# A change to a kernel

A Trainium2 kernel in raw Bass. Each change is traced through the code before it is run; then its result is given, and at the end why.

## The inputs

From the reference program:

~~~python
D_MODEL = 1024
BATCH = 1
SEQ = 512
DEPTH = 2
GRID_W = 64
CTX_LEN = 256
N_AB = (DEPTH + 1) // 2
N_C = DEPTH // 2
A_HEADS = 8
A_KV_HEADS = 2
A_HEAD_DIM = 64
A_WIDTH = A_HEADS * A_HEAD_DIM
A_KV_WIDTH = A_KV_HEADS * A_HEAD_DIM
WINDOW = 128
Q_BLOCK = WINDOW
ROPE_BASE = 10000.0
B_WIDTH = D_MODEL // 2
CONV_W = 3
AB_IN_WIDTH = 2 * A_WIDTH + 2 * A_KV_WIDTH + 4 * B_WIDTH
AB_OUT_WIDTH = A_WIDTH + B_WIDTH
C_HEADS = 8
C_KEY_DIM = 128
C_VAL_DIM = D_MODEL // C_HEADS
C_F_WIDTH = C_HEADS * C_KEY_DIM
C_I_WIDTH = C_HEADS * C_VAL_DIM
C_IN_WIDTH = 3 * C_F_WIDTH + 2 * C_I_WIDTH
CHUNK = 32
DEEPNORM_ALPHA = (2 * DEPTH) ** 0.25
DEEPNORM_BETA = (8 * DEPTH) ** -0.25
LN_EPS = 1e-5
RMS_EPS = 1e-6
N_EVEN = (DEPTH + 1) // 2
N_ODD = DEPTH // 2
HEAD_DIM = 64
ATT_HEADS = D_MODEL // (2 * HEAD_DIM)
ATT_WIDTH = ATT_HEADS * HEAD_DIM
ROPE_DIM = HEAD_DIM // 4
ROPE_THETA = 500000.0
DILATED_BRANCHES = ((128, 1), (512, 4), (2048, 16))
ATT_BLOCK = 128
NEG_INF = -1e30
def setup_inputs(seed=0):
    out = dict(first_inputs(seed))
    for name, value in second_inputs(seed + 1).items():
        if name != "x":
            out[name + "_2"] = value
    return out
def setup_inputs(seed=0):
    import zlib
    import numpy as np
    out = dict(_drawn_inputs(seed))
    spreads = {}
    factors = {'ctx': 3.771,
     'sink_ab': 64.0,
     'gnorm_c': 6.724,
     's5_a_re_2': 200.0,
     'rg_conv_b_2': 3.287,
     'rg_b_r_2': 62.602,
     'rg_b_i_2': 26.327,
     's5_a_im_2': 30.32,
     's5_log_dt_2': 36.08,
     's5_b_re_2': 42.248,
     's5_b_im_2': 40.176,
     's5_c_re_2': 41.632,
     's5_c_im_2': 40.872}
    for name, (base, spread) in spreads.items():
        noise = np.random.default_rng([zlib.crc32(name.encode()), seed]).standard_normal(out[name].shape)
        drawn = base * np.exp(spread * noise) if base else spread * noise
        out[name] = __import__('jax').numpy.asarray(drawn.astype(out[name].dtype))
    for name, factor in factors.items():
        out[name] = (out[name] * factor).astype(out[name].dtype)
    return out
~~~

## The kernel

This version passes the check below. Parts that the changes do not touch are left out, as marked.

~~~python
from contextlib import ExitStack
import numpy as np
import concourse.bass as bass
from concourse import mybir
F32 = mybir.dt.float32
U32 = mybir.dt.uint32
I32 = mybir.dt.int32
ALU = mybir.AluOpType
ACT = mybir.ActivationFunctionType
AX = mybir.AxisListType
P = 128
D = 1024
KD = D // P
L = 512
LC = 256
TL = L // P
TC = LC // P
LT = L + LC
HEADS = 8
DH = 64
AW = HEADS * DH
# ... lines 22 to 27 left out
WC = 256
WSLOTS = 3
HH = 2
LEVELS = (64, 32, 16, 8, 4, 2, 1)
# ... lines 32 to 40 stand in the diff
        at += n
    return out, at
def make_tables():
    lay, width = table_layout()
    t = np.zeros((P, width), np.float32)
    def put(name, a):
        t[:, lay[name][0]:lay[name][1]] = a
# ... lines 48 to 54 stand in the diff
    for qt in range(TL):
        q = qt * P + i[:, None]
        k = np.arange((qt + 1) * P)[None, :]
# ... lines 58 to 88 left out
    c0 = lay["cols"][0]
# ... lines 90 to 97 left out
def program(nc, a, out, stop=99):
    lay, tw = table_layout()
    ctx = ExitStack()
    with ctx:
        sems = {}
        def sem(name):
            if name not in sems:
                sems[name] = ctx.enter_context(nc.semaphore(name))
            return sems[name]
# ... lines 107 to 113 left out
        def view(at, *dims, name="part"):
            made_views[0] += 1
            t = nc.alloc_sbuf_tensor_at(f"{name}{made_views[0]}", [P, *dims], F32, offset=base + 4 * at)
            return t[(slice(None),) * (1 + len(dims))]
        TAB = view(take_words(tw), tw, name="tables")
        def tab(name, lo=0, hi=None):
            s, e = lay[name]
            return TAB[:, s + lo:(e if hi is None else s + hi)]
        IDENT, ONES = tab("ident"), tab("ones")
        VEC = view(take_words(256), 256, name="vectors")
        MOD = view(take_words(96), 2, 24, 2, name="mods")
        SM = view(take_words(512), 512, name="small")
        bc_at = take_words(2 * D)
# ... lines 127 to 129 left out
        x_at = take_words(6 * D)
        X = view(x_at, 6, D, name="resid")
        ht_at = take_words(KD * LT)
        HT = view(ht_at, KD, LT, name="acts")
        wr_at = take_words(WSLOTS * KD * WC)
        WR = view(wr_at, WSLOTS, KD, WC, name="weights_raw")
        hi_at = take_words(2 * KD * WC)
# ... lines 137 to 139 left out
        obank = [ctx.enter_context(nc.psum_tensor(f"obank{i}", [P, 512], F32)) for i in range(2)]
# ... lines 141 to 147 stand in the diff
        released = []
        w = work
        AQ = view(w, 4, LT, name="a_q")
        AKV = view(w + 3072, 2, LT, name="a_kv")
        AY = view(w + 4608, KD, LT, name="a_y")
        AGA, AGB = AY[:, 0:4, :], AY[:, 4:8, :]
        AU = view(w + 10752, 4, LT + 4, name="a_u")
        AVT = view(w + 13840, 6, P, name="a_v")
        APB = view(w + 14608, 2, 640, name="a_probs")
# ... lines 157 to 169 stand in the diff
        two_of = lambda flat, at, step: flat[:, at:at + 2 * step].rearrange("p (x t) -> p x t", x=2)
        HK, HP = [[two_of(flat, 0, LT) for flat in both] for both in (hk, hp)]
        HK_SIDES = [[two_of(flat, 0, LT + h)[:, :, 0:L] for h in LEVELS] for flat in hk]
        HP_REFS = [[two_of(flat, h - 1, LT + 1)[:, :, 0:L - h:2 * h] for h in LEVELS] for flat in hp]
        HW = [view(w + 12288 + 1024 * b, HH, L, name="h_w") for b in range(2)]
# ... lines 175 to 185 stand in the diff
        assert w + 20480 <= 53100, free
        STEPS = [(hb, j) for hb in range(HEADS // HH) for j in range(HH)]
        LAST = len(STEPS) - 1
        G_UNITS = [("g", c, part) for c in range(4) for part in range(2)]
        products = {}
        def c_slots(st):
            hb, j = STEPS[st]
            units = [("z", st + 1, part) for part in range(3)] if st + 1 < len(STEPS) else []
            if hb + 1 < HEADS // HH:
                units += [("iq"[j == 0], hb + 1, part) for part in range(2 if j == 0 else 3)]
            else:
# ... lines 197 to 203 stand in the diff
            return [halves[at[i]:at[i + 1]] for i in range(8)]
# ... lines 205 to 251 left out
        def parts(name, at, *dims):
            return nc.alloc_sbuf_tensor_at(name, [P, *dims], mybir.dt.float32r, offset=base + 4 * at)
        W_HI = parts("weights_hi", hi_at, 2, KD, WC)
# ... lines 255 to 260 stand in the diff
        OWN_HI = {"y10.0": Y1_HI[0], "y10.1": Y1_HI[1], "y11.0": Y1_HI[2], "y11.1": Y1_HI[1]}
        E_HI, E_LO = parts("e_out_hi", w + 11264, KD, L), parts("e_out_lo", w + 16384, KD, L)
        EW_HI = parts("e_weights_hi", ht_at + 4096, KD, WC)
        R_HI, R_LO = parts("r_out_hi", w + 16416, KD, L), parts("r_out_lo", w, KD, L)
# ... lines 265 to 267 left out
        HALVES = ((0, 6), (6, KF // 2))
# ... lines 269 to 274 left out
        splits = []
# ... lines 276 to 282 left out
        def wide(v):
            return v.rearrange("p k (h n) -> p (k h n)", h=1).rearrange("p (k n) -> p k n", k=4)
# ... lines 285 to 287 left out
        split_chunks = []
# ... lines 289 to 306 left out
        def read_of(label):
            _, e, k = units[label]
            return emptied[e], k
        def product_filled(unit):
            return sem("products_filled"), products[unit] + 1
        def product_emptied(unit):
            return sem("products_emptied"), products[unit] + 1
# ... lines 314 to 332 left out
        V_D, V_RCW, V_RCB, V_BR, V_BI, V_LAM = 128, 132, 164, 172, 180, 188
# ... lines 334 to 345 left out
        def cols(wap, c0, n=WC, k0=0, kt=KD):
# ... lines 347 to 364 left out
        for unit in Y_UNITS[:-3]:
# ... lines 366 to 378 left out
        for u, unit in enumerate(a_woven):
# ... lines 380 to 432 left out
        def _(pe):
            def take(label, engine):
# ... lines 435 to 438 left out
                by_engine[engine] += 1
# ... lines 440 to 452 stand in the diff
                last.then_inc(wused, 1)
                released.append((wused, 1 + sum(x is wused for x, _ in released)))
            def gemm_f(name, wt, c0, n, ctx_on, eng, lat_on=True, pieces=None, lhs=None, rhs=HT):
                wv = chunk(pieces or cols(wt, c0, n))
# ... lines 457 to 473 left out
            def split_chunk(name, pieces, kt=KD, by="a"):
                chunk(pieces, kt)
# ... lines 476 to 487 stand in the diff
                    pe.wait_ge(sem("w_lo_v"), by_v)
                else:
                    pe.wait_ge(sem("w_lo"), len(splits) - by_v)
                return w_hi, w_lo
# ... lines 492 to 497 left out
            def out_wide(name, wt, yh, yl, tiles_ready=None, rows_ready=None, before=None, c0=0):
                for c in range(c0, 2):
                    pair = []
                    for ci in range(2):
                        rows = wt[ci * 512:(ci + 1) * 512, c * 512:(c + 1) * 512].rearrange("(k p) n -> p k n", p=P)
                        hi, lo = (wide(v) for v in split_chunk(f"{name}{c}.{ci}", [(None, 4, rows)], KD))
                        by_rows = rows_ready and c == 0
                        for t, ks in ([(t, (k,)) for k in range(4) for t in range(TL)] if by_rows else
# ... lines 506 to 514 left out
                            o, ts = pair[t // 2][:, t % 2 * 512:(t % 2 + 1) * 512], slice(t * P, (t + 1) * P)
# ... lines 516 to 630 left out
            def mod_next(s):
                if s:
                    mod_turn(*MODS[s - 1])
                mod_rows(*MODS[s])
# ... lines 635 to 682 left out
            pe.wait_ge(sem("tables_in"), 16)
# ... lines 684 to 706 left out
            pe.wait_ge(sem("tables_in"), 32)
# ... lines 708 to 744 left out
            def between(unit):
# ... lines 746 to 763 left out
                ms = slice(m * P, (m + 1) * P)
# ... lines 765 to 776 left out
            for c in range(4):
                hi, lo = split_chunk(f"yc0.{c}", head_rows(c))
# ... lines 779 to 785 left out
            for t in range(TL):
                pe.wait_ge(sem("x1_ready"), t + 1)
# ... lines 788 to 793 left out
            pe.wait_ge(*read_of("h1.2"))
            pe.wait_ge(*read_of("h1.3"))
            wc = a["w_in_c"][0]
            C_COLS = {"q": 0, "i": 3072, "g": 4096}
            def c_pieces(kind, key):
                if kind == "z":
                    return [(d * P, P, wc[:, 1024 * (1 + d) + key * P:1024 * (1 + d) + (key + 1) * P]
# ... lines 801 to 841 stand in the diff
                W = HW[(7 * st + i) % 2]
                for c in range(TL):
                    cs = slice(c * P, (c + 1) * P)
# ... lines 845 to 851 left out
            def inside(st, whole):
                hb, j = STEPS[st]
                I_ = HI[hb % 2]
                pe.wait_ge(*read_of(f"lv{st}.6"))
# ... lines 856 to 862 left out
            def s5_rows():
# ... lines 864 to 866 left out
                pe.transpose(ps[:, 0:64], SROW[0:64, :], IDENT[0:64, 0:64]).then_inc(filled, 1)
            def turn_heads(hb, ps):
                pe.wait_ge(sem("c_y"), hb + 1)
# ... lines 870 to 876 stand in the diff
            for t in (4, 5):
# ... lines 878 to 892 stand in the diff
                Q_, I_ = HQ[q], HI[q]
                slots = c_slots(st)
                def between(i):
                    for kind, key, part, half in slots[i]:
# ... lines 897 to 907 left out
                    gate_row(1, 0)
# ... lines 909 to 915 stand in the diff
                    for j in js:
# ... lines 917 to 921 left out
                pe.wait_ge(*product_emptied(("q", hb, 1)))
# ... lines 923 to 1155 left out
            for nm, wt in (("r", a["rg_w_r_2"][0]), ("i", a["rg_w_i_2"][0])):
                wv = chunk([(0, WC, wt.rearrange("h (k p) j -> p (h k) j", p=P))])
# ... lines 1158 to 1168 left out
            out_wide("om", a["od_w_out_2"][0], R_HI, lambda y, ts: R_LO[:, y, ts], rows_ready=lambda y: (sem("rg_out_lo"), y + 1))
# ... lines 1170 to 1173 left out
        def _(sp):
            sp.dma_start(TAB[:, 0:TAB_FIRST], a["tables"][:, 0:TAB_FIRST]).then_inc(sem("tables_in"), 16)
            for c0, rows, n in ROWS:
                r = c0 % P
                sp.dma_start(VR[r:r + n, c0 // P, :], rows).then_inc(sem("rows_in"), 16)
            sp.dma_start(X[:, 0:TL, :], a["x"][0].rearrange("(t p) n -> p t n", p=P)).then_inc(sem("x_in"), 16)
# ... lines 1180 to 1195 stand in the diff
            link = ch_.link
            def pair(label, dst, c, ctx_, func=ACT.Copy):
                n, t0 = (LC, L) if ctx_ else (L, 0)
# ... lines 1199 to 1201 left out
            def hi_upto(name):
                while made["a"] <= split_no[name]:
                    i = made["a"]
                    made["a"] += 1
                    slot, kt, w_hi, loaded, count_, by, done, _ = splits[i]
# ... lines 1207 to 1247 left out
            def mod_next(s):
                if s:
                    mod_columns(*MODS[s - 1])
                mod_row_copy(*MODS[s])
# ... lines 1252 to 1374 left out
            def take_product(unit):
                kind, k, part = unit
                act.wait_ge(*product_filled(unit))
                ps = product_bank(unit)
                two = ps[:, :].rearrange("p (t c) -> p t c", t=2)
                if kind == "z" and part < 2:
                    ins = act.activation(HZ[k % 2][:, part, 0:L], ps[:, 0:L], ACT.Copy)
                elif kind == "z":
                    ins = act.activation(HZ[k % 2][:, :, L:LT], two, ACT.Copy)
                elif kind == "q":
                    ins = act.activation(HQ[k % 2][:, part, :], ps[:, 0:L], ACT.Silu)
                elif kind == "i":
                    ins = act.activation(HI[k % 2][:, 2 * part:2 * part + 2, :], two, ACT.Copy)
                else:
                    if unit == G_UNITS[0]:
                        act.wait_ge(sem("hg_w"), 7 * (LAST - 1))
# ... lines 1391 to 1396 stand in the diff
                act.activation(t[:, :, :], t[:, :, :], ACT.Exp, scale=-1.0).then_inc(sem("hg_small"), 1)
# ... lines 1398 to 1402 left out
            def keys(st):
                if st >= 2:
                    act.wait_ge(sem("hg_w"), 7 * (st - 1))
                act.wait_ge(*product_emptied(("z", st, 2)))
                act.activation(HK[st % 2][:, :, :], HZ[st % 2][:, :, :], ACT.Sigmoid, scale=-1.0).then_inc(sem("hg_k"), 1)
            def state_factors(st):
                b = st % 2
                act.wait_ge(sem("hg_sums"), st + 1)
                act.activation(DEC[b], DEC[b], ACT.Exp)
                act.activation(HZ[b][:, 1, :], HP[b][:, 1, :], ACT.Exp)
                act.wait_ge(sem("hg_k"), st + 1)
                for c in range(TL + TC):
                    cs = slice(c * P, (c + 1) * P)
                    act.activation(HZ[b][:, 0, cs], HP[b][:, 0, cs], ACT.Exp, scale=-1.0, bias=PL[b][:, 0, c:c + 1])
                for c in range(TL):
                    cs = slice(c * P, (c + 1) * P)
                    act.activation(HT_[b][:, 1, cs], HP[b][:, 1, cs], ACT.Exp, scale=-1.0, bias=PL[b][:, 1, c:c + 1])
                act.activation(HT_[b][:, 0, 0:L], HP[b][:, 0, 0:L], ACT.Exp).then_inc(sem("hg_exps"), 1)
# ... lines 1421 to 1423 left out
            def root(hbs, n):
                ms = SM[:, 160:192].rearrange("p (t h) -> p t h", t=TL)[:, :, HH * hbs.start:HH * hbs.stop]
                act.wait_ge(sem("c_ms"), n)
                act.activation(ms, ms, ACT.Sqrt, scale=1.0 / P, bias=EPS_RMS).then_inc(sem("c_root"), 1)
            def s5_row_loads():
                act.wait_ge(*read_of(f"lv{LAST}.0"))
# ... lines 1430 to 1434 left out
            def heads_hi(hb):
                act.wait_ge(*fill_of(f"cy{hb}"))
                act.activation(C_HI[:, HH * hb:HH * hb + HH, :], bank(f"cy{hb}")[:, :].rearrange("p (j t) -> p j t", j=HH),
                               ACT.Copy, scale=GN).then_inc(sem("cy_hi"), 1)
# ... lines 1439 to 1444 stand in the diff
            small_exp(0)
# ... lines 1446 to 1458 stand in the diff
                slots = c_slots(st)
                def between(i):
                    for kind, key, part, half in slots[i]:
# ... lines 1462 to 1465 left out
                for part, n in enumerate((4 * HH, HH)):
                    act.wait_ge(*fill_of(f"kt{st}.{part}"))
                    act.activation(HKT[part][:, :, :], bank(f"kt{st}.{part}")[:, 0:n * P].rearrange("p (h c) -> p h c", h=n),
                                   ACT.Copy).then_inc(emptied["a"], 1)
# ... lines 1470 to 1479 stand in the diff
                if more:
                    keys(st + 1)
                    small_exp(st + 1)
# ... lines 1483 to 1490 stand in the diff
                between(5)
                if more:
# ... lines 1493 to 1547 left out
            for t in range(TL):
                act.wait_ge(sem("y_var"), t + 1)
                act.activation(SM[:, 96 + t:97 + t], SM[:, 105 + 2 * t:106 + 2 * t], ACT.Sqrt, bias=EPS_LN).then_inc(sem("y_root"), 1)
# ... lines 1551 to 1556 stand in the diff
                               ACT.Copy).then_inc(emptied["a"], 1)
# ... lines 1558 to 1562 left out
            for c in range(2):
                act.wait_ge(*fill_of(f"eu{c}"))
                act.activation(U_TOK[:, 8 * c:8 * c + 8, :, :].rearrange("p j s c -> p s j c"),
                               bank(f"eu{c}")[:, :].rearrange("p (s j c) -> p s j c", s=CH, j=8), ACT.Copy).then_inc(emptied["a"], 1)
            for k in range(2):
                s5_weights(k)
            for k in range(2):
                act.activation(SBR4[k][:, :, :, :], SBB[k].unsqueeze(2).to_broadcast([P, PAIRS, CH, SC_]),
                               ACT.Copy).then_inc(sem("s5_rep"), 1)
# ... lines 1572 to 1709 left out
        def _(dve):
# ... lines 1711 to 1860 left out
                    link(dve.tensor_tensor(blocks[:, 3, :], blocks[:, 3, :], tab("win_hi"), ALU.add))
                else:
                    link(dve.tensor_tensor(blocks[:, 2, :], blocks[:, 2, :], tab("win_lo"), ALU.add))
            def attention(kind, PB, PT, scale, sink, finish, fill=None):
                n = NT_ATT[kind] * HEADS
                for what, i in att_events(n, FILLS[kind]):
# ... lines 1867 to 1871 left out
                    elif what == "scores":
# ... lines 1873 to 1887 left out
                        if i % 2 and sink:
                            s0, b0, p0 = 64 + 8 * (qt % 2) + place - 1, col - 1, place - 1
# ... lines 1890 to 1910 left out
                    elif what == "finish":
                        qt = i
                        dve.wait_ge(sem(f"{kind}_values"), (qt + 1) * HEADS)
# ... lines 1914 to 1923 left out
            modulated(1, "h1.", (0, 2))
            layer_norm(2, "x1", 4, 6, 32)
# ... lines 1926 to 1932 stand in the diff
                z = HZ[st % 2]
                dve.wait_ge(*product_emptied(("z", st, 2)))
                dve.scalar_tensor_tensor(out=HT_[st % 2][:, :, :], in0=z[:, :, :], scalar=-1.0, in1=z[:, :, :],
                                         op0=ALU.mult, op1=ALU.max).then_inc(sem("hg_abs"), 1)
            def log_f_and_sums(st):
                b = st % 2
                dve.wait_ge(sem("hg_ln"), st + 1)
                dve.scalar_tensor_tensor(out=HT_[b][:, :, :], in0=HZ[b][:, :, :], scalar=0.0, in1=HT_[b][:, :, :],
                                         op0=ALU.min, op1=ALU.subtract).then_inc(sem("hg_lf"), 1)
# ... lines 1942 to 1945 left out
                dve.tensor_tensor_scan(HP[b][:, 0, 0:L], tab("chunk"), HT_[b][:, 0, 0:L], 0.0, ALU.mult, ALU.add)
                dve.tensor_tensor_scan(HP[b][:, 0, L:LT], tab("chunk", 0, LC), HT_[b][:, 0, L:LT], 0.0, ALU.mult, ALU.add)
                dve.tensor_tensor_scan(HP[b][:, 1, 1:L], HT_[b][:, 1, 0:L - 1], tab("chunk", 1, L), 0.0, ALU.add, ALU.mult)
                link(dve.tensor_tensor_scan(HP[b][:, 1, L + 1:LT], HT_[b][:, 1, L:LT - 1], tab("chunk", 1, LC), 0.0, ALU.add, ALU.mult))
# ... lines 1950 to 1963 left out
            def level_operand(g):
                st, li = divmod(g, 7)
                hb, j = STEPS[st]
# ... lines 1967 to 1973 left out
            def diagonal(st):
                dve.wait_ge(*fill_of(f"dg{st}"))
                src = bank(f"dg{st}")[:, 0:L].rearrange("p (j c) -> p j c", j=TL)
# ... lines 1977 to 2007 left out
                            link(ins)
# ... lines 2009 to 2019 stand in the diff
                else:
                    dve.scalar_tensor_tensor(out=o, in0=ps, scalar=QS, in1=o, op0=ALU.mult, op1=ALU.add).then_inc(emptied["v"], 1)
# ... lines 2022 to 2033 left out
            def normed_heads(hb):
                if hb == 0 or hb == 3:
                    dve.wait_ge(sem("c_root"), 2 if hb else 1)
                    ms = MS[:, :, HH * hb:HH * (hb + 1 if hb else 3)]
                    link(dve.reciprocal(ms, ms))
                dve.wait_ge(*product_emptied(("g", hb, 1)))
# ... lines 2040 to 2046 stand in the diff
            def heads_lo(hb):
                dve.wait_ge(sem("cy_hi"), hb + 1)
                dve.scalar_tensor_tensor(out=C_LO[hb][:, :, :], in0=bank(f"cy{hb}")[:, :].rearrange("p (j t) -> p j t", j=HH), scalar=GN,
                                         in1=C_HI[:, HH * hb:HH * hb + HH, :], op0=ALU.mult, op1=ALU.subtract).then_inc(emptied["v"], 1)
                dve.wait_ge(*read_of(f"cy{hb}"))
# ... lines 2052 to 2057 stand in the diff
            for st, (hb, _) in enumerate(STEPS):
                more = st + 1 < len(STEPS)
                dve.wait_ge(*product_emptied(("q", hb, 1)))
# ... lines 2061 to 2168 left out
                ins.then_inc(sem("s5_bblk"), 1)
            s5_angles()
# ... lines 2171 to 2176 stand in the diff
                    dve.wait_ge(*read_of(f"y1{c}.{t // 2}"))
                else:
# ... lines 2179 to 2389 left out
            def e_woven(unit):
# ... lines 2391 to 2402 left out
                elif unit[0] == "w_lo":
                    slot, kt, w_hi, _, _, _, done, count_ = splits[split_no[unit[1]]]
                    dve.wait_ge(done, count_)
                    dve.tensor_tensor(W_LO[slot][:, 0:kt, :], WR[:, slot, 0:kt, :], w_hi[:, 0:kt, :], ALU.subtract).then_inc(sem("w_lo_v"), 1)
                elif unit[0] == "y_lo":
                    y_lo_e(unit[1], unit[1], slice(4 if unit[1] == TL - 1 else 0, KD))
            def y_lo_e(n, t, ys):
# ... lines 2410 to 2415 stand in the diff
                while made["v"] <= split_no[name]:
                    i = made["v"]
                    made["v"] += 1
                    slot, kt, w_hi, loaded, count_, by, done, _ = splits[i]
# ... lines 2420 to 2422 left out
                    dve.wait_ge(*released[split_chunks[i - 2]])
                    dve.tensor_copy(w_hi[:, 0:kt, :], WR[:, slot, 0:kt, :]).then_inc(done, 1)
# ... lines 2425 to 2553 left out
        def _(pool):
# ... lines 2555 to 2567 left out
            def lo_upto(name):
                while made["lo"] <= split_no[name]:
# ... lines 2570 to 2573 left out
                    slot, kt, w_hi = splits[i][:3]
                    pool.wait_ge(*splits[i][6:8])
                    pool.tensor_tensor(W_LO[slot][:, 0:kt, :], WR[:, slot, 0:kt, :], w_hi[:, 0:kt, :], ALU.subtract).then_inc(sem("w_lo"), 1)
            lo_upto("q0")
            for i in range(2 * KD):
                t0, t1 = ((0, L), (L, LT))[i // KD]
                pool.wait_ge(sem("h_hi"), i + 1)
                pool.tensor_tensor(H_LO[:, i % KD, t0:t1], HT[:, i % KD, t0:t1], H_HI[:, i % KD, t0:t1], ALU.subtract).then_inc(sem("h_lo"), 1)
            lo_upto("bg1")
            for qt in range(6):
                ts = slice(qt * P, (qt + 1) * P)
# ... lines 2585 to 2587 left out
                    lo_upto("y0.3")
# ... lines 2589 to 2602 stand in the diff
                        pool.wait_ge(sem("hg_sums"), st + 2)
                    if more:
# ... lines 2605 to 2621 left out
            def s5_tables():
                link = pool_link
                def doubled(js, k):
                    n = 1 << k
                    lo, hi = slice(0, n), slice(n, 2 * n)
# ... lines 2627 to 2704 left out
~~~

## The check

Each version is built for the chip and then run in the instruction-level simulator with its race detector on. The run must end, and the outputs must be finite and agree with the reference within bounds. A version can fail by a data race, a semaphore race, a deadlock, NaN or inf, wrong values, a read of memory that it has not written, or a refusal by the build. The simulator fills memory that was never written with NaN and refuses most reads of bytes that still belong to an earlier tile.

## Change 1, to the kernel above

~~~diff
--- before.py
+++ after.py
@@ -32,9 +32,8 @@
 TWO_PI = 2.0 * np.pi
 MAGIC = 12582912.0
 def table_layout():
-    sizes = [("ident", P), ("ones", P), ("pick", 2), ("win_lo", P), ("win_hi", P), ("dil", 1280),
-             ("lv", P * len(LEVELS)), ("rot_ax", P), ("rot_pt", P),
-             ("cos_ax", L), ("sin_ax", L), ("chunk", L), ("cols", 6)]
+    sizes = [("ident", P), ("ones", P), ("pick", 8), ("cols", 8), ("lv", P * len(LEVELS)), ("rot_ax", P), ("rot_pt", P),
+             ("chunk", L), ("win_lo", P), ("win_hi", P), ("cos_ax", L), ("sin_ax", L), ("dil", 1280)]
     at, out = 0, {}
     for name, n in sizes:
         out[name] = (at, at + n)
@@ -48,7 +47,7 @@
     i = np.arange(P)
     put("ident", np.eye(P))
     put("ones", 1.0)
-    put("pick", i[:, None] % 32 == np.arange(2)[None, :])
+    put("pick", i[:, None] % 32 == np.arange(8)[None, :])
     put("win_lo", np.where(i[None, :] >= i[:, None], 0.0, NEG))
     put("win_hi", np.where(i[None, :] <= i[:, None], 0.0, NEG))
     off = 0
@@ -141,7 +140,7 @@
         filled = sem("psum_filled")
         emptied = {"v": sem("dve_emptied"), "a": sem("act_emptied")}
         units, order, by_engine = {}, [], {"v": 0, "a": 0}
-        chunks = []
+        chunks, slot_of, arrival, held_before, holder, next_slot = [], [], [], [], {}, [0]
         wload = [sem(f"weights{i}") for i in range(WSLOTS)]
         wcount = [0] * WSLOTS
         wused = sem("weights_used")
@@ -157,13 +156,15 @@
         APT = view(w + 15888, 2, 640, name="a_probs_t")
         ACV = view(w + 18192, 2, LT, name="a_conv")
         ROT = view(w + 14608, 2, L, name="rot")
-        TAB_FIRST = lay["pick"][1]
+        TAB_FIRST, DIL = lay["pick"][1], lay["dil"][0]
+        X_KEPT = nc.dram_tensor("x_kept", (TL, P, D), F32).ap()
+        x_back_after = []
         DG = view(w + 18192, KD, P, name="gate_diag_")
         VR = view(w, 2, P, name="vec_rows")
         MR = view(w + 19728, 2, WC, name="mod_rows_")
         ATMP = view(w + 20240, 2, WC, name="a_tmp")
         SC = view(w + 20752, KD, 32, name="silu_cond")
-        PICK = tab("pick")
+        PICK = tab("pick", 0, 2)
         assert w + 21008 <= 53100
         HZ, HT_ = [[view(w + 6144 * b + 1536 * k, HH, LT, name=name) for b in range(2)] for k, name in enumerate(("h_z", "h_t"))]
         hk, hp = [[view(w + 6144 * b + at, 2 * (LT + P // 2), name=name) for b in range(2)] for at, name in ((3072, "h_k"), (4608, "h_p"))]
@@ -175,11 +176,13 @@
         HQ = [view(w + 14336 + 1024 * b, HH, L, name="h_q") for b in range(2)]
         HI = [view(w + 16384 + 1536 * b, 6, HH * P, name="h_i") for b in range(2)]
         HSC = [view(bc_at + L * b, TL, P, name="h_scores") for b in range(2)]
-        HKS = view(w + 19456, L, name="h_keys")
+        own_at = lay["win_lo"][0]
+        HKS = TAB[:, own_at + 2 * D:own_at + 2 * D + L]
+        assert lay["dil"][1] == own_at + 2 * D + L
         xc = x_at + 4 * D
         HS = view(xc, 5, 2, P, name="h_states")
         HKT = [view(gt_at + D, 4 * HH, P, name="h_kt"), view(xc + 1280, HH, P, name="h_kt")]
-        HO = view(hi_at, TL, D, name="h_out")
+        HO = view(hi_at, HEADS, TL, P, name="h_out")
         CG = [view(at, TL, WC, name="c_gate") for at in (w + 14336, w + 16384, w, w + 1024)]
         HSQ = view(bc_at + D, TL, P, name="h_sq")
         GN = SM[:, 376:377]
@@ -197,7 +200,7 @@
                 units += G_UNITS[3:] if j else G_UNITS[:3]
             halves = [unit + (half,) for unit in units for half in range(2)]
             if st == LAST:
-                share = (2, 2, 2, 2, 2, 0, 0, 0)
+                share = (1, 1, 2, 2, 2, 2, 0, 0)
             else:
                 share = (2, 2, 2, 1, 0, 2, 1, 0) if len(units) == 5 else (2, 2, 2, 1, 1, 2, 2, 0)
             at = [sum(share[:i]) for i in range(9)]
@@ -255,6 +258,26 @@
         W_LO = [parts(f"weights_lo{i}", wr_at + i * KD * WC, KD, WC) for i in range(WSLOTS)]
         H_HI, H_LO = parts("ab_in_hi", x_at, KD, LT), parts("ab_in_lo", ht_at, KD, LT)
         Y_HI, Y_LO = parts("ab_out_hi", ht_at, KD, LT), parts("ab_out_lo", w + 4608, KD, LT)
+        C_XH, C_XH2 = parts("c_in_hi", x_at, TL, KD, P), parts("c_in_hi_ctx", own_at, 2, KD, P)
+        C_XL = parts("c_in_lo", ht_at, KD, LT)
+        C_SPLIT = [("i", 0)]
+        for hb, j in STEPS[:-1]:
+            C_SPLIT += [("z", HH * hb + j + 1), ("iq"[j == 0], hb + 1) if hb + 1 < HEADS // HH else ("g", 0)]
+        C_SPLIT = C_SPLIT[:15] + [("g", 1), ("g", 2), ("g", 3)]
+        C_IN_WR = [parts(f"c_w_hi{i}", wr_at + i * KD * WC, KD, WC) for i in range(WSLOTS)]
+        C_IN_HO = parts("c_w_hi_early", hi_at + KD * WC, KD, WC)
+        C_LATE = [(0, 6, parts("c_w_hi_late", w + 19456, 6, WC)), (6, KD, parts("c_w_hi_late2", bc_at + 1536, 2, WC))]
+        c_chunk, c_wr_slot, c_before = {}, [], []
+        def c_hi_homes(i):
+            if i % 2:
+                return [(0, KD, C_IN_WR[c_wr_slot[0]])]
+            return C_LATE if i >= 12 else [(0, KD, C_IN_HO)]
+        def c_parts_made(i):
+            return sum(len(c_hi_homes(n)) for n in range(i + 1))
+        def c_hi(i, k):
+            return [home[:, k - k0, :] for k0, k1, home in c_hi_homes(i) if k0 <= k < k1][0]
+        def c_x_hi(t, k):
+            return C_XH[:, t, k, :] if t < TL else C_XH2[:, t - TL, k, :]
         C_HI = parts("c_out_hi", w + 4096, KD, L)
         C_LO = [parts(f"c_out_lo{hb}", at, HH, L) for hb, at in enumerate((w + 2048, w + 3072, w + 8192, w + 11264))]
         Y1_HI = [parts(f"c_weights_hi{i}", at, KD, WC) for i, at in enumerate((xc, w + 12288, w + 9216))]
@@ -440,13 +463,21 @@
                 units[label] = (n, engine, by_engine[engine])
                 order.append(label)
                 return ring[n % 3]
-            def chunk(pieces, kt=KD):
+            def reserve(pieces, kt=KD, slot=None):
                 n = len(chunks)
-                s = n % WSLOTS
+                s = next_slot[0] if slot is None else slot
+                next_slot[0] = (s + 1) % WSLOTS
                 chunks.append((pieces, kt))
                 wcount[s] += 16 * len(pieces)
-                pe.wait_ge(wload[s], wcount[s])
-                return WR[:, s]
+                slot_of.append(s)
+                arrival.append(wcount[s])
+                held_before.append(holder.get(s))
+                holder[s] = n
+                return n
+            def chunk(pieces, kt=KD):
+                n = reserve(pieces, kt)
+                pe.wait_ge(wload[slot_of[n]], arrival[n])
+                return WR[:, slot_of[n]]
             def used_with_unit():
                 released.append((filled, len(order)))
             def used_now(last):
@@ -476,12 +507,12 @@
                 n = len(chunks) - 1
                 split_no[name] = len(splits)
                 split_chunks.append(n)
-                w_hi, w_lo = OWN_HI[name] if name in OWN_HI else W_HI[:, len(splits) % 2], W_LO[n % WSLOTS]
+                w_hi, w_lo = OWN_HI[name] if name in OWN_HI else W_HI[:, len(splits) % 2], W_LO[slot_of[n]]
                 if name == "em1.0":
                     w_hi = EW_HI
                 hi_done, hi_list = hi_of[by]
                 hi_list.append(name)
-                splits.append((n % WSLOTS, kt, w_hi, wload[n % WSLOTS], wcount[n % WSLOTS], by, hi_done, len(hi_list)))
+                splits.append((slot_of[n], kt, w_hi, wload[slot_of[n]], arrival[n], by, hi_done, len(hi_list)))
                 pe.wait_ge(hi_done, len(hi_list))
                 by_v = sum(x in split_no for x in LO_BY_V)
                 if name in LO_BY_V:
@@ -801,41 +832,83 @@
                              .rearrange("(k p) n -> p k n", p=P)) for d in range(2)]
                 return cols(wc, C_COLS[kind] + key * WC)
             C_PARTS = {"z": 3, "q": 2, "i": 3, "g": 2}
-            c_weights, c_release = {}, {}
+            c_raw, c_release, c_left = {}, {}, {}
+            c_before.extend(split_chunks[-2:])
+            def c_reserve(kind, key, slot=None):
+                c_chunk[kind, key] = n = reserve(c_pieces(kind, key), slot=slot)
+                assert n == len(released)
+                c_release[kind, key], c_left[kind, key] = n, C_PARTS[kind]
+                released.append((None, 0))
+            def c_ready(kind, key):
+                if (kind, key) not in C_SPLIT:
+                    c_reserve(kind, key)
+                    n = c_chunk[kind, key]
+                    pe.wait_ge(wload[slot_of[n]], arrival[n])
+                    c_raw[kind, key] = WR[:, slot_of[n]]
+                    return
+                i = C_SPLIT.index((kind, key))
+                if i:
+                    c_reserve(kind, key, slot_of[c_chunk["i", 0]] if i % 2 == 0 else c_odd_slot[0])
+                if (kind, key) == ("g", 3):
+                    holder[c_wr_slot[0]] = c_chunk["g", 3]
+                    x_back_after.append(len(chunks) + 1)
+                pe.wait_ge(sem("c_w_hi"), c_parts_made(i))
+                pe.wait_ge(sem("c_w_lo"), c_parts_made(i))
+                c_raw[kind, key] = None
             def product(unit):
                 product_half(unit, 0)
                 product_half(unit, 1)
             def product_half(unit, half):
                 kind, key, part = unit
                 if half == 0:
-                    if part == 0:
-                        c_weights[kind, key] = chunk(c_pieces(kind, key))
-                        c_release[kind, key] = len(released)
-                        released.append((None, 0))
+                    if (kind, key) not in c_raw:
+                        c_ready(kind, key)
                     n = products[unit] = len(products)
                     if n >= 2:
                         pe.wait_ge(sem("products_emptied"), n - 1)
                 n = products[unit]
-                wv = c_weights[kind, key]
+                wv = c_raw[kind, key]
                 ps = obank[n % 2]
-                if kind in "zq" and part < 2:
+                if wv is None:
+                    last = split_half(unit, half, ps)
+                elif part < 2:
                     for k in range(KD // 2 * half, KD // 2 * (half + 1)):
                         last = pe.matmul(ps[:, 0:L], wv[:, k, part * P:(part + 1) * P], HT[:, k, 0:L],
                                          start=k == 0, stop=k == KD - 1)
-                elif kind == "z":
+                else:
                     for k in range(KD):
                         last = pe.matmul(ps[:, half * LC:(half + 1) * LC], wv[:, k, half * P:(half + 1) * P], HT[:, k, L:LT],
-                                         start=k == 0, stop=k == KD - 1)
-                else:
-                    t = 2 * part + half
-                    for k in range(KD):
-                        last = pe.matmul(ps[:, half * WC:(half + 1) * WC], HT[:, k, t * P:(t + 1) * P], wv[:, k, :],
                                          start=k == 0, stop=k == KD - 1)
                 if half == 0:
                     return
                 last.then_inc(sem("products_filled"), 1)
-                if part == C_PARTS[kind] - 1:
+                c_left[kind, key] -= 1
+                if c_left[kind, key] == 0:
                     released[c_release[kind, key]] = (sem("products_filled"), n + 1)
+            def split_half(unit, half, ps):
+                kind, key, part = unit
+                i = C_SPLIT.index((kind, key))
+                lo = W_LO[slot_of[c_chunk[kind, key]]]
+                if kind in "zq" and part < 2:
+                    for k in range(KD // 2 * half, KD // 2 * (half + 1)):
+                        ms = slice(part * P, (part + 1) * P)
+                        pe.matmul(ps[:, 0:L], c_hi(i, k)[:, ms], C_XH[:, :, k, :], start=k == 0, stop=False)
+                        pe.matmul(ps[:, 0:L], c_hi(i, k)[:, ms], C_XL[:, k, 0:L], start=False, stop=False)
+                        last = pe.matmul(ps[:, 0:L], lo[:, k, ms], C_XH[:, :, k, :], start=False, stop=k == KD - 1)
+                elif kind == "z":
+                    o, ms = ps[:, half * LC:(half + 1) * LC], slice(half * P, (half + 1) * P)
+                    for k in range(KD):
+                        pe.matmul(o, c_hi(i, k)[:, ms], C_XH2[:, :, k, :], start=k == 0, stop=False)
+                        pe.matmul(o, c_hi(i, k)[:, ms], C_XL[:, k, L:LT], start=False, stop=False)
+                        last = pe.matmul(o, lo[:, k, ms], C_XH2[:, :, k, :], start=False, stop=k == KD - 1)
+                else:
+                    t = 2 * part + half
+                    o = ps[:, half * WC:(half + 1) * WC]
+                    for k in range(KD):
+                        pe.matmul(o, c_x_hi(t, k), c_hi(i, k), start=k == 0, stop=False)
+                        pe.matmul(o, c_x_hi(t, k), lo[:, k, :], start=False, stop=False)
+                        last = pe.matmul(o, C_XL[:, k, t * P:(t + 1) * P], c_hi(i, k), start=False, stop=k == KD - 1)
+                return last
             def levels(st, i):
                 pe.wait_ge(sem("hg_w"), 7 * st + i + 1)
                 ps = take(f"lv{st}.{i}", "v")
@@ -870,7 +943,7 @@
                 for j in range(HH):
                     for t in range(TL):
                         h = HH * hb + j
-                        last = pe.transpose(ps[:, j * L + t * P:j * L + (t + 1) * P], HO[:, t, h * P:(h + 1) * P], IDENT)
+                        last = pe.transpose(ps[:, j * L + t * P:j * L + (t + 1) * P], HO[:, h, t, :], IDENT)
                 last.then_inc(filled, 1)
             product(("z", 0, 0))
             product(("z", 0, 1))
@@ -878,15 +951,22 @@
                 pe.wait_ge(sem("x1_ready"), t + 1)
                 turn_tiles("h1.", X, (t,), "va"[t % 2])
             product(("q", 0, 0))
+            c_reserve("i", 0)
             pe.wait_ge(*read_of("h1.4"))
             pe.wait_ge(*read_of("h1.5"))
             product(("z", 0, 2))
             product(("q", 0, 1))
             mod_next(14)
+            pe.wait_ge(sem("c_in_lo"), 1)
+            product(("i", 0, 2))
+            c_odd_slot = [slot_of[-1]]
+            mod_next(15)
+            c_wr_slot.append(slot_of[-1])
+            c_before.append(len(chunks) - 1)
+            pe.wait_ge(sem("c_in_lo_v"), 2)
             product(("i", 0, 0))
-            mod_next(15)
+            pe.wait_ge(sem("c_in_lo"), 3)
             product(("i", 0, 1))
-            product(("i", 0, 2))
             mod_turn(1, 11)
             for st, (hb, hj) in enumerate(STEPS):
                 b, q = st % 2, hb % 2
@@ -909,7 +989,7 @@
                 between(0)
                 if st:
                     inside(st - 1, True)
-                pe.wait_ge(*product_emptied(("i", hb, 2)))
+                pe.wait_ge(*product_emptied(("i", hb, 2 if hb else 1)))
                 for part, js in enumerate((range(0, 4), range(4, 5))):
                     pe.wait_ge(*read_of(f"kt{st}.{part}"))
                     ps = take(f"su{st}.{part}", "v")
@@ -1180,16 +1260,20 @@
             sp.dma_start(X[:, TL:6, :], a["ctx"][0].rearrange("(t p) n -> p t n", p=P)).then_inc(sem("x_in"), 16)
             for n, (pieces, kt) in enumerate(chunks):
                 if n == 10:
-                    sp.dma_start(TAB[:, TAB_FIRST:tw], a["tables"][:, TAB_FIRST:tw]).then_inc(sem("tables_in"), 16)
-                if n >= WSLOTS:
-                    sp.wait_ge(*released[n - WSLOTS])
+                    sp.dma_start(TAB[:, TAB_FIRST:DIL], a["tables"][:, TAB_FIRST:DIL]).then_inc(sem("tables_in"), 16)
+                if held_before[n] is not None:
+                    sp.wait_ge(*released[held_before[n]])
                 for c0, m, src in pieces:
-                    slot = WR[:, n % WSLOTS]
+                    slot = WR[:, slot_of[n]]
                     if c0 == "rows":
                         p0, p1, k0, k1 = m
-                        sp.dma_start(slot[p0:p1, k0:k1, :], src).then_inc(wload[n % WSLOTS], 16)
+                        sp.dma_start(slot[p0:p1, k0:k1, :], src).then_inc(wload[slot_of[n]], 16)
                         continue
-                    sp.dma_start(wide(slot)[:, 0:m, :] if c0 is None else slot[:, 0:kt, c0:c0 + m], src).then_inc(wload[n % WSLOTS], 16)
+                    sp.dma_start(wide(slot)[:, 0:m, :] if c0 is None else slot[:, 0:kt, c0:c0 + m], src).then_inc(wload[slot_of[n]], 16)
+                if n == x_back_after[0]:
+                    for t in range(TL):
+                        sp.wait_ge(sem(f"x_kept{t}"), 16)
+                        sp.dma_start(X[:, t, :], X_KEPT[t]).then_inc(sem(f"x_back{t}"), 16)
         @block.scalar
         def _(act):
             ch_ = Chain(act, "act_chain")
@@ -1391,6 +1475,13 @@
                     ins = act.activation(CG[k][:, 2 * part:2 * part + 2, :], two, ACT.Silu)
                 ins.then_inc(sem("products_emptied"), 1)
             DEC = [SM[:, 128 + 12 * b:140 + 12 * b] for b in range(2)]
+            def c_weights_hi(i):
+                n = c_chunk[C_SPLIT[i]]
+                for before in (c_before[:2], c_before[2:])[i] if i < 2 else (c_chunk[C_SPLIT[i - 2]],):
+                    act.wait_ge(*released[before])
+                act.wait_ge(wload[slot_of[n]], arrival[n])
+                for k0, k1, home in c_hi_homes(i):
+                    act.activation(home[:, :, :], WR[:, slot_of[n], k0:k1, :], ACT.Copy).then_inc(sem("c_w_hi"), 1)
             def small_exp(st):
                 t = HT_[st % 2]
                 act.wait_ge(sem("hg_abs"), st + 1)
@@ -1439,6 +1530,7 @@
             take_product(("z", 0, 0))
             take_product(("z", 0, 1))
             h1_tile(5)
+            c_weights_hi(0)
             take_product(("q", 0, 0))
             take_product(("z", 0, 2))
             keys(0)
@@ -1446,13 +1538,14 @@
             log1p(0)
             take_product(("q", 0, 1))
             mod_next(14)
+            take_product(("i", 0, 2))
+            mod_next(15)
+            state_factors(0)
+            c_weights_hi(1)
             take_product(("i", 0, 0))
-            state_factors(0)
             level_exp(0)
             level_exp(1)
-            mod_next(15)
             take_product(("i", 0, 1))
-            take_product(("i", 0, 2))
             mod_columns(1, 11)
             for st, (hb, d) in enumerate(STEPS):
                 more = st + 1 < len(STEPS)
@@ -1470,10 +1563,14 @@
                 if st == 0:
                     gate_table(1, 0)
                 level_exp(7 * st + 2)
+                if not more:
+                    c_weights_hi(2 * st + 2)
                 between(0)
                 if st == LAST:
                     s5_row_loads()
                 level_exp(7 * st + 3)
+                if more:
+                    c_weights_hi(2 * st + 2)
                 between(1)
                 level_exp(7 * st + 4)
                 between(2)
@@ -1483,8 +1580,12 @@
                 level_exp(7 * st + 5)
                 if more:
                     log1p(st + 1)
+                else:
+                    c_weights_hi(2 * st + 3)
                 between(3)
                 level_exp(7 * st + 6)
+                if more:
+                    c_weights_hi(2 * st + 3)
                 between(4)
                 if more:
                     state_factors(st + 1)
@@ -1551,6 +1652,7 @@
                 square_x(1, t, C_JUNK)
             act.wait_ge(sem("x2_ready"), 4)
             act.dma_start(EPOS.bitcast(I32), a["positions_2"][0].partition_broadcast(P)).then_inc(sem("pos_in"), 16)
+            act.dma_start(TAB[:, DIL:tw], a["tables"][:, DIL:tw]).then_inc(sem("dil_in"), 16)
             def s5_weights(k):
                 act.wait_ge(*fill_of(f"sw{k}1"))
                 act.activation(SWT[k][:, 8:16, :], bank(f"sw{k}1")[:, :].rearrange("p (j c) -> p j c", j=8),
@@ -1926,7 +2028,18 @@
             if stop <= 1:
                 return
             modulated(1, "h1.", (4,))
+            for t in range(6):
+                if t < TL:
+                    dve.wait_ge(sem(f"x_kept{t}"), 16)
+                if t % 2:
+                    dve.wait_ge(*read_of(f"h1.{t}"))
+                home = C_XH[:, t] if t < TL else C_XH2[:, t - TL]
+                dve.tensor_copy(home, HT[:, :, t * P:(t + 1) * P]).then_inc(sem("c_in_hi"), 1)
             QS = 128.0 ** -0.5
+            def c_in_lo(t):
+                dve.wait_ge(*product_filled(("q", 0, 1)))
+                ts = slice(t * P, (t + 1) * P)
+                dve.tensor_tensor(C_XL[:, :, ts], HT[:, :, ts], C_XH[:, t], ALU.subtract).then_inc(sem("c_in_lo_v"), 1)
             DEC = [SM[:, 128 + 12 * b:140 + 12 * b].rearrange("p (h c) -> p h c", h=HH) for b in range(2)]
             PL = [SM[:, 352 + 12 * b:364 + 12 * b].rearrange("p (h c) -> p h c", h=HH) for b in range(2)]
             def abs_z(st):
@@ -2009,11 +2122,11 @@
             def across(st):
                 dve.wait_ge(*fill_of(f"oi{st}"))
                 ps = bank(f"oi{st}")[:, 0:L].rearrange("p (t c) -> p t c", t=TL)
-                dve.tensor_scalar(HO[:, :, st * P:(st + 1) * P], ps, QS, None, ALU.mult).then_inc(emptied["v"], 1)
+                dve.tensor_scalar(HO[:, st], ps, QS, None, ALU.mult).then_inc(emptied["v"], 1)
                 dve.wait_ge(*read_of(f"oi{st}"))
             def inside(st, whole):
                 dve.wait_ge(*fill_of(f"oo{st}"))
-                o = HO[:, :, st * P:(st + 1) * P]
+                o = HO[:, st]
                 ps = bank(f"oo{st}")[:, 0:L].rearrange("p (t c) -> p t c", t=TL)
                 if whole:
                     dve.tensor_scalar(o, ps, QS, None, ALU.mult).then_inc(emptied["v"], 1)
@@ -2040,7 +2153,7 @@
                 for t in range(TL):
                     for j in range(HH):
                         h = HH * hb + j
-                        o = HO[:, t, h * P:(h + 1) * P]
+                        o = HO[:, h, t, :]
                         last = dve.scalar_tensor_tensor(out=o, in0=o, scalar=MS[:, t, h:h + 1], in1=CG[hb][:, t, j * P:(j + 1) * P],
                                                         op0=ALU.mult, op1=ALU.mult)
                 last.then_inc(sem("c_y"), 1)
@@ -2052,6 +2165,8 @@
             MS = SM[:, 160:192].rearrange("p (t h) -> p t h", t=TL)
             abs_z(0)
             log_f_and_sums(0)
+            c_in_lo(0)
+            c_in_lo(1)
             state_operands(0)
             dve.wait_ge(*read_of("mod1.11"))
             gate_diag(1, 0)
@@ -2171,6 +2286,8 @@
             Y_TMP = view(w + 18432, 2, 512, name="y_tmp")
             def y1_join(c, t):
                 dve.wait_ge(*tile_done("y1", c, t))
+                if c == 0:
+                    dve.wait_ge(sem(f"x_back{t}"), 16)
                 ins = dve.tensor_tensor(Y_TMP[:, t % 2, :], tile_bank("y1", c, t), GT[:, 0, c * 512:(c + 1) * 512], ALU.mult)
                 if t % 2:
                     ins.then_inc(emptied["v"], 1)
@@ -2410,6 +2527,7 @@
                 ts = slice(t * P, (t + 1) * P)
                 dve.wait_ge(sem("ey_hi"), n + 1)
                 dve.tensor_tensor(E_LO[:, ys, ts], EY[:, ys, ts], E_HI[:, ys, ts], ALU.subtract).then_inc(sem("ey_lo"), 1)
+            dve.wait_ge(sem("dil_in"), 16)
             attention("E", EPB, EPT, 0.125, False, finish_e, e_woven)
             y_lo_e(TL, TL - 1, slice(0, 4))
             def hi_upto(name):
@@ -2589,14 +2707,36 @@
                 pool.wait_ge(sem("y_hi"), qt + 1)
                 pool.tensor_tensor(Y_LO[:, :, ts], AY[:, :, ts], Y_HI[:, :, ts], ALU.subtract).then_inc(sem("y_lo"), 1)
             lo_upto("yc0.3")
+            def c_weights_lo(i):
+                s = slot_of[c_chunk[C_SPLIT[i]]]
+                pool.wait_ge(sem("c_w_hi"), c_parts_made(i))
+                for k0, k1, home in c_hi_homes(i):
+                    pool.tensor_tensor(W_LO[s][:, k0:k1, :], WR[:, s, k0:k1, :], home[:, :, :], ALU.subtract).then_inc(sem("c_w_lo"), 1)
             if stop >= 2:
+                for t in range(TL):
+                    pool.wait_ge(sem("x1_ready"), t + 1)
+                    pool.dma_start(X_KEPT[t], X[:, t, :]).then_inc(sem(f"x_kept{t}"), 16)
+                c_weights_lo(0)
+                pool.wait_ge(sem("c_in_hi"), 6)
+                pool.wait_ge(*product_filled(("z", 0, 2)))
+                in_tiles = lambda v: v.rearrange("p k (t c) -> p t k c", c=P)
+                pool.tensor_tensor(in_tiles(C_XL[:, :, L:LT]), in_tiles(HT[:, :, L:LT]), C_XH2[:, :, :, :], ALU.subtract).then_inc(sem("c_in_lo"), 1)
+                pool.wait_ge(*product_filled(("q", 0, 1)))
+                for t in (2, 3):
+                    ts = slice(t * P, (t + 1) * P)
+                    pool.tensor_tensor(C_XL[:, :, ts], HT[:, :, ts], C_XH[:, t], ALU.subtract).then_inc(sem("c_in_lo"), 1)
                 pool.wait_ge(sem("hg_sums"), 1)
                 level_args(0)
                 level_args(1)
+                c_weights_lo(1)
                 for st in range(len(STEPS)):
                     more = st + 1 < len(STEPS)
                     for i in range(2, 7):
                         level_args(7 * st + i)
+                        if i == (3 if more else 2):
+                            c_weights_lo(2 * st + 2)
+                        if i == (6 if more else 5):
+                            c_weights_lo(2 * st + 3)
                     if st == LAST:
                         lo_upto("y10.0")
                     if more:
~~~

### Trace

1. Hunks in order.
- Tables reordered; `pick` and `cols` widened to 8; `PICK = tab("pick", 0, 2)`.
- Chunk bookkeeping becomes `slot_of`, `arrival`, `held_before`, `holder`, `next_slot`.
- `X_KEPT` in DRAM; `HKS` moves into TAB; `HO` becomes `[HEADS, TL, P]`; the last `share` changes.
- New float32r homes: `C_XH`, `C_XH2`, `C_XL`, `C_IN_WR`, `C_IN_HO`, `C_LATE`.
- PE: `reserve`, `c_reserve`, `c_ready`, `split_half`, and a new order for `i0`.
- SP: two-stage table load, waits by holder, X reload.
- ACT: `c_weights_hi` and the `dil` DMA. DVE: `c_in_hi`, `c_in_lo`, waits on `x_back` and `dil_in`. Pool: X save, `c_weights_lo`, lo parts of the inputs.

2. Table words: ident 0, ones 128, pick 256, cols 264, lv 272, rot_ax 1168, rot_pt 1296, chunk 1424, win_lo 1936, win_hi 2064, cos 2192, sin 2704, dil 3216 to 4496. The old width was 4488, so growth is 32 bytes. `own_at` = 1936; `C_XH2` is 2·8·128 = 2048 words, 1936 to 3984; `HKS` is 3984 to 4496. The assert `lay["dil"][1] == own_at + 2 * D + L` gives 4496 = 4496. `C_XH2` uses `own_at` as an arena word, so TAB must start at word 0. The allocator is left out, but TAB is the first printed `take_words`.

3. Are covered tables needed afterwards? `lv`, `chunk`, `rot_*` and `cols` lie below 1936. win, cos and sin serve the first attention, which ends before `x1`. The `dil` table is loaded by ACT after `x2_ready` reaches 4, past every product, and DVE executes `dve.wait_ge(sem("dil_in"), 16)` before `attention("E", ...)`. Closed on the printed lines.

4. C_SPLIT: 0 i0, 1 z1, 2 q1, 3 z2, 4 i1, 5 z3, 6 q2, 7 z4, 8 i2, 9 z5, 10 q3, 11 z6, 12 i3, 13 z7, 14 g0, 15 g1, 16 g2, 17 g3. `c_slots` meets the keys in this order: step st uses 2st+1 and 2st+2; step 6 also starts g1, and step 7 ends g1 and runs g2 and g3.

5. Slots, assuming one chunk per `mod_next` (the body of `mod_rows` is left out): z0 A, q0 B, i0 C, mod14 A, mod15 B. Hence `c_odd_slot` = A and `c_wr_slot` = B; even raw weights use C. z1 in A waits for mod14. q1 in C waits for i0, whose release is set by `c_left` although its parts run 2, 0, 1. Hi of z1 goes to B, and ACT waits `c_before[2:]`, the mod15 chunk that last held B. No chunk enters B until `holder[c_wr_slot[0]]` names g3. Each lo overwrites its raw slot only after `c_w_hi`.

6. Could `C_IN_HO` collide with `HO`? It begins at hi_at+2048, exactly `HO[:, 4]`. Index 10 is made in step 4 and read by q3 in step 4. PE forms head st-1 through `inside(st - 1, True)` in step st, so head 4 is evacuated in step 5, after the DVE wait on `oo4`. The Trainium skill's TensorE page says MATMULs complete in program order, so that fill covers q3's reads. Index 12, made in step 5, already uses `C_LATE`. The call sites of `across` are left out; a whole `inside` overwrites its head, so `across` fits only the last head, 7.

7. `C_LATE`: w+19456 to w+20992 and bc_at+1536 to bc_at+2048. `HI[1]` ends at w+19456, `HSQ` at bc_at+1536, and `HKS` has left the first range. MR, ATMP and SC belong to earlier work, and the last mod turn precedes step 0. SROW's address is left out, so its overlap cannot be checked.

8. Counts. `c_parts_made(i)` is i+1 through 11, then 13 at 12, 14 at 13, 16 at 14, 17 at 15, 19 at 16, 20 at 17. ACT alone increments `c_w_hi` in index order, and Pool alone `c_w_lo`. `c_in_lo` (Pool) reaches 1 for ctx and 3 after tiles 2 and 3; `c_in_lo_v` (DVE) reaches 2. PE waits 1, then 2 on the other, then 3, matching i parts 2, 0, 1. No mixed incrementers appear.

9. Prologue cycle? PE order z00, z01, q00, z02, q01, i02, i00, i01 equals ACT's take order. i02 is product 5 and needs four emptied; ACT has taken five before mod14. ACT's `c_weights_hi(0)` needs the old splits and i0's load, which SP issues after q0's. `state_factors(0)` needs DVE's `log_f_and_sums(0)`, placed before `c_in_lo`. `c_weights_hi(1)` needs mod15 released and z1 loaded, both independent of the untaken i00. `("i", hb, 2 if hb else 1)` names the last part of i0. No cycle.

10. Step trips. Step 0: z1 fills slots 0 to 2, q1 starts in slot 3; ACT makes index 2 before `between(1)` and Pool after argument 3. Index 3 waits for z1's release, already reached in slot 2, before `between(4)`. Step 6: g1 first appears in slot 6, after ACT's hi 15; Pool's lo 15 follows argument 6. Step 7: share 1,1,2,2,2,2 puts g1's end in slot 1, g2 in 2 and 3, g3 in 4 and 5; ACT makes 16 before `between(0)` and 17 before `between(3)`, needing only g0 and g1 released. Closed, as far as the left-out waits of `level_args` allow.

11. HT becomes `C_XL` in place. Raw readers are z00, z01, q00, q01 and z02. Pool waits for z02's fill before ctx; DVE and Pool wait for q01's before the latent tiles; the hi copies are covered by `c_in_hi` 6 on Pool and, on DVE, by the links of `log_f_and_sums(0)`, which stands between them and `c_in_lo`. Does DVE's own copy of tile 4 read HT safely? A vector read after write needs more than queue order per the Trainium skill's VectorE page. Four tile copies stand between, and the page says one intervening DVE op removes the staleness; whether the detector also wants a wait depends on `modulated`, left out. The later `c_in_lo` reads have links in between.

12. X: `C_XH` covers exactly X[0:4]. DVE waits `x_kept{t}`, and odd tiles also wait ACT's `h1.t`; even tiles were filled from PE and emptied by DVE. `x_back_after` = index of the second chunk after g3. The first takes B, where `held_before` is g3, so SP has waited for the last product before reloading X. `y1_join` waits `x_back{t}` at c == 0; c == 1 follows on the same queue.

13. Operands: all hi and lo parts are float32r written by ACT, DVE or Pool into SBUF; the Pool operands are SBUF only. `C_XH[:, :, k, :]` is 4×128 moving against `ps[:, 0:L]`, 512 columns, one bank; `start` and `stop` close each group of 24 matmuls. The context halves are sequential in one bank, so the second `start` clears bits, not data. `HO[:, st]` is `[P, TL, P]` and matches `ps`, and the transposes and the norm index the new layout.

14. No fault follows from the printed lines. The riskiest access is the reuse of X[0:4] and its reload, closed by `holder[c_wr_slot[0]] = c_chunk["g", 3]` together with the `x_kept` and `x_back` waits. What remains is the tile 4 self-read and the unseen SROW address; if either bites, a race is the likeliest failure. The forecast is a pass.

Verdict before the run: it passes the check (chance of passing: 69 in 100).

### Result

The version failed with a data race.

~~~text
RaceCondition: Single-core race (core 0)
READ(acts8_56) without proper synchronization with prior op WRITE(acts8_56) which is DVE instruction #477, but this READ is only synchronized with DVE instructions through #475.
Prior Instruction I-15122 : DVE TensorScalarPtr wait:S[psum_filled]>=215 out=[dt.float32@acts8_56_set+512:[[6144, 128], [1, 128]]] in=[dt.float32@ring1_set:[[1024, 128], [1, 128]], dt.float32@mods3_51_set+65:[[96, 128], [1, 1]], dt.float32@mods3_51_set+49:[[96, 128], [1, 1]]] op0=AluOpType.mult reverse0=False op1=AluOpType.add reverse1=False apply_transpose=False is_tensor_scalar_addr=False is_scalar_tensor_tensor=False is_tensor_tensor_scan=False negate_second_output=False 
Current Instruction I-15140 : DVE TensorCopy out=[dt.float32r@c_in_hi_ctx_152_set:[[2048, 128], [1, 1024]]] in=[dt.float32@acts8_56_set+512:[[6144, 128], [768, 8], [1, 128]]]  update:S[c_in_hi]++1
~~~

## Trying a fix

Step 11 asked about this read and left it open. The write is DVE instruction #477, the first k block of tile 4 at `acts`+512. The `TensorCopy` into `c_in_hi_ctx` is covered only through #475. The loop waits on `read_of` only under `if t % 2:`, so tile 4 gets none.

~~~diff
--- before.py
+++ after.py
@@ -2032,6 +2032,5 @@
                 if t < TL:
                     dve.wait_ge(sem(f"x_kept{t}"), 16)
-                if t % 2:
-                    dve.wait_ge(*read_of(f"h1.{t}"))
+                dve.wait_ge(*read_of(f"h1.{t}"))
                 home = C_XH[:, t] if t < TL else C_XH2[:, t - TL]
                 dve.tensor_copy(home, HT[:, :, t * P:(t + 1) * P]).then_inc(sem("c_in_hi"), 1)
~~~

`read_of("h1.4")` is the count that PE already awaits before it reads tile 4 for z02, so it should cover all of its k blocks. Tiles 0 and 2 were emptied earlier by the same engine, so their waits add no cycle. No address or count changes. The remaining risk is a later fault in the new homes, slots or X reload that this race hid, since much of that code is left out. Chance of passing: 66 in 100.

The patched version passed the check.

The passing run confirms that tile 4's missing wait was the fault (the patched version was not run on a chip) and that no later fault was hidden behind it. The patch cures it with a real ordering. For tiles 0 and 2 the added waits were not shown to be needed, since the failing run reported no race there. It gives up no part of the change. That `read_of("h1.4")` covers every k block rested on the left-out body of `modulated`.

## Why change 1 failed

The deciding rule comes from the message and from the Trainium skill's VectorE page: a read after write on one engine is not made safe by queue order or by the DRAIN, and the check asks for a wait or an explicit drain that covers the last write. Before the change these lines held no DVE read of tile 4; PE read it, after `pe.wait_ge(*read_of("h1.4"))`.

That page also measured on trn2 that one intervening DVE op removes the staleness. Four whole-tile copies stand between here, so stale data on a chip is unlikely (not run), and the objection is mainly the checker's.

The trace in hindsight. Step 11 reached this pair, asking "Does DVE's own copy of tile 4 read HT safely?", and left open whether the detector wants a wait. The error is in step 14, which forecast a pass with that question unanswered. The sentence "one intervening DVE op removes the staleness" could not answer it, because it is a measurement about silicon; the check orders accesses by waits and explicit drains, and the four copies add none that covers the write.

The printed code leaned towards the race: the loop waits on `read_of` for odd tiles only, and elsewhere the DVE waits for its own result explicitly, as `across` does with `dve.wait_ge(*read_of(f"oi{st}"))` after its increment. The body of `modulated` is left out, so certainty was not available, but a race was the likelier forecast.

Step 14 kept this read as a remainder and still ranked the X reload above it. Its other remainder, SROW's address, is not touched by the repair, and the patched version passed with it. The widths of step 2 and the `C_SPLIT` indices of step 4 hold. Step 8's part counts are wrong from index 12 on, where `C_LATE` adds two parts at once: `c_parts_made` gives 14, 15, 17, 18, 20 and 21 for 12 to 17, each one more than the trace says. That slip did not matter to the outcome, since the PE and Pool waits take the count from the function and ACT and Pool increment once per home.

To carry over. When a new VectorE instruction reads what earlier VectorE instructions wrote, find the wait or the explicit drain that covers the last of those writes; intervening ops may spare the chip but do not satisfy the race detector. A wait guarded by parity or engine needs its skipped cases checked one by one.
